# A change to a kernel

A Trainium2 kernel in raw Bass. Each change is traced through the code before it is run; then its result is given, and at the end why.

## The inputs

From the reference program:

~~~python
D_MODEL = 1024
BATCH = 1
SEQ = 1024
DEPTH = 1
DEC_BATCH = 8
DEC_SEQ = 8
PAST_LEN = 512
PAGE_SIZE = 128
DA_HEADS = 4
DA_HD = 64
DA_VD = 2 * DA_HD
DA_WIDTH = DA_HEADS * DA_VD
DA_QK = DA_HEADS * 2 * DA_HD
RW_HEADS = 8
RW_HD = 64
RW_WIDTH = RW_HEADS * RW_HD
RW_W_RANK = 64
RW_A_RANK = 64
RW_G_RANK = 128
RW_PROJ = 3 * RW_WIDTH + RW_W_RANK + RW_A_RANK + RW_G_RANK
RW_GN_EPS = 64e-5
MIX_WIDTH = DA_WIDTH + RW_WIDTH
IN_PROJ = 2 * DA_QK + DA_WIDTH + RW_PROJ
PEER_HEADS = 8
PEER_NKEYS = 128
PEER_EXPERTS = PEER_NKEYS * PEER_NKEYS
PEER_KD = 128
PEER_TOPK = 16
PEER_CHUNK = 128
ROPE_THETA = 10000.0
Q_BLOCK = 128
NORM_EPS = 1e-6
NEG_INF = -1e30
kernel_name = 'hybrid_diffattn_rwkv7_peer_step'
~~~

The reference program's inputs, by name, type and shape:

~~~text
x_prompt: float32 [1, 1024, 1024]
x_sample: float32 [8, 8, 1024]
cache_k: float32 [1, 40, 128, 4, 128]
cache_v: float32 [1, 40, 128, 4, 128]
state_wkv: float32 [1, 8, 8, 64, 64]
state_shift: float32 [1, 8, 1792]
page_table: int32 [8, 4]
attn_norm: float32 [1, 1024]
w_in: float32 [1, 1024, 3328]
w_out: float32 [1, 1024, 1024]
da_lambda_q1: float32 [1, 64]
da_lambda_k1: float32 [1, 64]
da_lambda_q2: float32 [1, 64]
da_lambda_k2: float32 [1, 64]
da_subln: float32 [1, 128]
rw_mu: float32 [1, 1792]
rw_w0: float32 [1, 512]
rw_w_up: float32 [1, 64, 512]
rw_a0: float32 [1, 512]
rw_a_up: float32 [1, 64, 512]
rw_g_up: float32 [1, 128, 512]
rw_k_k: float32 [1, 512]
rw_k_a: float32 [1, 512]
rw_r_k: float32 [1, 8, 64]
rw_ln_w: float32 [1, 512]
rw_ln_b: float32 [1, 512]
ffn_norm: float32 [1, 1024]
peer_wq: float32 [1, 1024, 2048]
peer_sub_keys: float32 [1, 8, 2, 128, 128]
peer_u: float32 [1, 16384, 1024]
peer_v: float32 [1, 16384, 1024]
final_norm: float32 [1024]
~~~

## The kernel

This version passes the check below. Parts that the changes do not touch are left out, as marked.

~~~python
from contextlib import ExitStack
import numpy as np
import concourse.bass as bass
from concourse import mybir
F32 = mybir.dt.float32
U32 = mybir.dt.uint32
I32 = mybir.dt.int32
ALU = mybir.AluOpType
ACT = mybir.ActivationFunctionType
AX_X = mybir.AxisListType.X
P = 128
D = 1024
KD = D // P
SEQ = 1024
PT = SEQ // P
NT = PT + 1
ROWS = NT * P
SB, ST = 8, 8
# ... lines 19 to 22 left out
H = 4
HD = 64
VD = 128
QK = H * 2 * HD
RH = 8
RD = 64
RW = RH * RD
RP = 3 * RW + 64 + 64 + 128
IN = 2 * QK + H * VD + RP
CH = 64
# ... lines 33 to 35 left out
LAM0 = 0.2
PH = 8
# ... lines 38 to 40 left out
class Chain:
    def __init__(self, eng, sem, start=0, carrier=None, first=0):
        self.eng, self.sem, self.n, self.carrier = eng, sem, start + first, carrier
    def __call__(self, ins):
        ins.then_inc(self.sem, 1)
        self.n = self.n + 1
        self.eng.wait_ge(self.sem, self.n)
        if self.carrier is not None:
            carry(self.eng, self.carrier)
class Mem:
    def __init__(self, nc, ctx, tag):
        self.nc, self.ctx, self.tag, self.sems = nc, ctx, tag, []
    def sb(self, name, shape, dt=F32):
        return self.ctx.enter_context(self.nc.sbuf_tensor(f"{self.tag}_{name}", shape, dt))
    def ps(self, name, shape, dt=F32):
        return self.ctx.enter_context(self.nc.psum_tensor(f"{self.tag}_{name}", shape, dt))
    def sem(self, name, from_zero=False):
        sem = self.nc.alloc_semaphore(f"{self.tag}_{name}")
        if not from_zero:
            self.sems.append(sem)
        return sem
    def prime(self):
        engines = (self.nc.sync, self.nc.gpsimd, self.nc.tensor, self.nc.scalar, self.nc.vector)
        for n, s in enumerate(self.sems):
# ... lines 65 to 78 left out
LAST = NT - 1
# ... lines 80 to 82 left out
NJ = P // 8
QUART = D // 4
PER = NJ * PH
# ... lines 86 to 89 left out
KEYS = PAST + ST
IG = 512
NG = (IN + IG - 1) // IG
NQ, NV = 2 * QK // IG, (2 * QK + H * VD) // IG
CW = 2 * QW
# ... lines 95 to 123 stand in the diff
        s = min((s for s in range(len(streams)) if at[s] < len(costs[s])), key=lambda s: spent[s] / left[s])
        spent[s], at[s] = spent[s] + costs[s][at[s]], at[s] + 1
        order.append(s)
# ... lines 127 to 143 stand in the diff
        order += [("T", c, 0), ("T", c, 1), ("R", c - 1, 0), ("R", c - 1, 1)]
    return order + [("R", 2 * PH - 1, 0), ("R", 2 * PH - 1, 1)]
def rows_of(t):
    return P if t < LAST else SROWS
def peer(nc, T):
    slots = [(t, j, h) for t in range(NT) for j in range(NJ if t < LAST else NJ // 2) for h in range(PH)]
# ... lines 150 to 168 stand in the diff
                yield from stage[kind](arg)
        for streams in FILL:
            open_ = [through(items) for items in streams]
            for s_ in merged(streams):
                next(open_[s_])
            for stream in open_:
                if next(stream, "end") != "end":
                    raise ValueError("steps are left over")
        front, choice = through([item for window in DURING for item in window]), None
        for n in range(TOTAL):
            t, k = n // PER, n % PER
            if k == 0 and t < LAST:
# ... lines 181 to 190 stand in the diff
        return next(i for i, tiles in enumerate(passes) if t in tiles)
    def units_before(tiles):
# ... lines 193 to 199 stand in the diff
        return sum(1 for _, n in ip_units[:units] if n >= NQ)
    def wk_evicted(u):
        half = wk_units[u][2]
        return half, sum(1 for v_ in wk_units[:u + 1] if v_[2] == half)
    def cols_of(n):
        return min(IG, IN - n * IG)
# ... lines 206 to 210 left out
    with ExitStack() as ctx:
        m = Mem(nc, ctx, "pe")
        ident = m.sb("ident", [P, P])
        st = m.sb("st", [P, 24])
        eps = m.sb("eps", [P, 2])
        iota = m.sb("iota", [P, TOPK])
        mod8 = m.sb("mod8", [P, 8])
        by8 = m.sb("by8", [P, NJ])
        lane = m.sb("lane", [P, 8])
        mod32 = m.sb("mod32", [P, 4, 32])
# ... lines 221 to 265 left out
        lam = m.sb("lam", [P, 4])
# ... lines 267 to 269 left out
        inv = m.sb("inv", [P, 4])
        hst = m.sb("hst", [P, 4, H])
        with ExitStack() as early:
            e = Mem(nc, early, "ip")
            ip_w = e.sb("w", [P, 2, KD, IG])
# ... lines 275 to 280 stand in the diff
                ip_xT = Mem(nc, inner, "ip").sb("xT", [P, MOST, KD, P])
            with ExitStack() as inner:
                i_ = Mem(nc, inner, "ip")
                wqT = i_.sb("wqT", [P, 2, D])
                wkc = i_.sb("wkc", [P, 2, KD, NK])
            e.sb("hold_x", [P, MOST, KD, P])
            with ExitStack() as inner:
                ip_o = Mem(nc, inner, "ip").sb("o", [P, 2, 3, IG])
# ... lines 289 to 299 left out
        with ExitStack() as early:
            e = Mem(nc, early, "tm")
# ... lines 302 to 310 left out
        with ExitStack() as early:
# ... lines 312 to 314 left out
                p = Mem(nc, inner, "tm").sb("p", [P, RP])
# ... lines 316 to 320 left out
            with ExitStack() as inner:
                i_ = Mem(nc, inner, "tm")
                X = i_.sb("X", [P, RH, CH])
# ... lines 324 to 337 left out
        with ExitStack() as early:
            e = Mem(nc, early, "at")
            lam_in = e.sb("lam_in", [P, 4, HD])
            lam_pr = e.sb("lam_pr", [P, 2, HD])
# ... lines 342 to 373 left out
        with ExitStack() as early:
# ... lines 375 to 386 left out
            with ExitStack() as inner:
                i_ = Mem(nc, inner, "tm")
# ... lines 389 to 404 left out
        with ExitStack() as early:
            ipB = Mem(nc, early, "ip").ps("B", [P, 3, 512])
        psO = m.ps("psO", [P, 4, QUART])
        psH = m.ps("psH", [P, 512])
        psW = m.ps("psW", [P, 512])
# ... lines 410 to 415 stand in the diff
        dve_chain = m.sem("dve_chain")
        gathered = [m.sem(f"gathered{b}") for b in range(NBUF)]
        f = sems("fg", """hn_in y_in gy_in pick_ready hnR_done hnR_ready gl_ready dotted gelu_done Z_ready v_used out_taken
            y_squared y_summed y_root y_ready y_stored""")
        c = sems("tk", """sc_read best_read below_ready exp_done idxE_ready idx_turned idx_ready gateE_ready gate_turned
            gate_ready""")
        ip = sems("ip", "x_in rope_in summed squared scaled turned xT done rotated copied split mu_in shift_in shifted shift_stored")
        ip_w_in = [m.sem(f"ip_w_in{i}") for i in range(2)]
        ip_stored = [m.sem(f"ip_stored{i}") for i in range(2)]
        wk = sems("wk", "keys_in done")
        wk_stored = [m.sem(f"wk_stored{i}") for i in range(2)]
        wk_out = [m.sem(f"wk_out{i}") for i in range(2)]
        s = sems("tm", """act_part dve_part p_in sstate_in lo_turned lora_done cum_done turned copied
            paired masked ml_ready x_done x_copied y_done t_ready sp_ready r_done r_copied sa_done sa_copied yy_done
            st_done state_ready big_ready y_centered y_squared y_sum y_root out_ready state_stored""")
        at = sems("at", """k_in q_in v_in lam_dots lam_exp turned copied scored
            max_ready exp_done A_ready A_turned AT_ready pv_done o_copied o_squared o_sums o_root o_ready
            page_in pidx_ready sconst_in kp_turned kp_copied ATs_done ATs_copied pickw_ready oT_copied""")
        kp_in = [m.sem(f"at_kp_in{i}") for i in range(2)]
        vp_in = [m.sem(f"at_vp_in{i}") for i in range(2)]
        vnew_in = [m.sem(f"at_vnew_in{i}") for i in range(2)]
        w_out_in = [m.sem(f"op_w_out_in{i}") for i in range(2)]
        op = sems("op", """h_in gf_in turned copied summed added h_stored squared root hn_ready
            hn_stored hn_turned hnT scores_done sc_copied""")
        wk_in = [m.sem(f"op_wk_in{i}") for i in range(2)]
# ... lines 441 to 445 left out
        def stored_of(units, i):
            return sum(48 if n >= NV else 16 for _, n in ip_units[i:units:2])
        def split_of(units):
            return sum(1 for _, n in ip_units[:units] if n >= NV)
        @block.sync
        def _(sp):
            def project_stored(tiles):
                unit = units_before(tiles) + NG * len(tiles)
                for i in range(2):
                    sp.wait_ge(ip_stored[i], stored_of(unit, i))
            def load_w(i):
                name, n = loads[i]
                cn = cols_of(n) if name == "w_in" else IG
                sp.dma_start(ip_w[:, i % 2, :, 0:cn], T[name].rearrange("(k p) n -> p k n", p=P)[:, :, n * IG:n * IG + cn]
                             ).then_inc(ip_w_in[i % 2], 16)
            def project(tiles):
                base, first = units_before(tiles), loads_before(tiles)
# ... lines 463 to 475 stand in the diff
                    if u and u % len(tiles) == 0:
                        i = first + u // len(tiles) - 1
                        if i + 2 < len(loads):
                            sp.wait_ge(ip["done"], base + u)
                            load_w(i + 2)
                    if u:
                        g_ = base + u - 1
                        t, n = ip_units[g_]
                        cn = cols_of(n)
                        if n < NQ:
                            sp.wait_ge(ip["rotated"], rotated_of(g_ + 1))
                            sp.dma_start(T["q" if n == 0 else "k_all"][rows(t), :], ip_o[:, g_ % 2, 0, :]
                                         ).then_inc(ip_stored[g_ % 2], 16)
                        else:
                            sp.wait_ge(ip["copied"], copied_of(g_ + 1))
                            at_ = slice((n - NV) * IG, (n - NV) * IG + cn)
                            sp.dma_start(T["v_all"][rows(t), :] if n < NV else T["p_all"][rows(t), at_],
                                         ip_o[:, g_ % 2, 0, 0:cn]).then_inc(ip_stored[g_ % 2], 16)
                        if n >= NV:
                            sp.wait_ge(ip["split"], split_of(g_ + 1))
                            for i, dst in enumerate((moved_rows, kept_rows)):
                                sp.dma_start(dst[rows(t), at_], ip_o[:, g_ % 2, 1 + i, 0:cn]).then_inc(ip_stored[g_ % 2], 16)
                    yield
# ... lines 499 to 509 stand in the diff
                    sp.dma_start(lam_in[:, n, :], T[name].partition_broadcast(P)).then_inc(const_in, 16)
                sp.dma_start(causal[:], T["causal"]).then_inc(const_in, 16)
                sp.dma_start(subln[:], T["da_subln"].partition_broadcast(P)).then_inc(const_in, 16)
                sp.dma_start(iota[:], T["iota16"].partition_broadcast(P)).then_inc(const_in, 16)
                sp.dma_start(mu[:], T["rw_mu"].partition_broadcast(P)).then_inc(ip["mu_in"], 16)
                sp.dma_start(p[0:SB, :], T["shift"]).then_inc(ip["shift_in"], 16)
                sp.wait_ge(set_up, 7)
                sp.dma_start(wa_0[0:1, :], T["rw_w0"].unsqueeze(0)).then_inc(tm_const_in, 16)
                sp.dma_start(wa_0[64:65, :], T["rw_a0"].unsqueeze(0)).then_inc(tm_const_in, 16)
                for n in vec:
                    sp.dma_start(vec[n][:], T["rw_" + n].partition_broadcast(P)).then_inc(tm_const_in, 16)
                sp.dma_start(wa_up[0:64, :], T["rw_w_up"]).then_inc(tm_const_in, 16)
                sp.dma_start(wa_up[64:128, :], T["rw_a_up"]).then_inc(tm_const_in, 16)
                sp.dma_start(g_up[:], T["rw_g_up"]).then_inc(tm_const_in, 16)
                for dst, n in ((eye[:], "eye"), (cum[:], "cum_p"), (tot[:, 0:4], "tot_p"), (tri[:], "tri_p"), (lev[:], "levels")):
                    sp.dma_start(dst, T[n]).then_inc(tm_const_in, 16)
            def fold_keys(_):
                for k in range(WK_STEPS):
                    u = k - 2
                    if 0 <= u < len(wk_units):
# ... lines 530 to 536 stand in the diff
                                sp.wait_ge(wk_out[i], n)
                            sp.dma_start(wk_rows.rearrange("(k p) n -> p k n", p=P)[:, :, c_ * NK:(c_ + 1) * NK],
                                         wkc[:, c_ % 2]).then_inc(wk_stored[c_ % 2], 16)
                    yield
            def load_p(t):
                project_stored(passes[pass_of(t)])
# ... lines 543 to 551 left out
                else:
# ... lines 553 to 557 left out
                    for dst, n in ((sstate, "state"), (seq_of, "seq_of"), (seq_row, "seq_row"), (cum, "cum_s"), (tot, "tot_s"),
                                   (tri, "tri_s")):
                        sp.dma_start(dst[:], T[n]).then_inc(s["sstate_in"], 16)
# ... lines 561 to 563 left out
            def mix_in_time(t):
                for k in TM_LABELS:
                    if k == 0 and t == 0:
                        sp.wait_ge(at["lam_dots"], 1)
                        sp.wait_ge(ip["shift_stored"], 16)
                        load_p(0)
                    if k == 2:
                        if t:
                            sp.wait_ge(op["scores_done"], NC * t)
# ... lines 573 to 595 left out
            def attend_sample():
                for dst, name in ((new_mask, "new_mask"), (coef, "coef"), (pickp, "pick"), (prow, "prow")):
                    sp.dma_start(dst[:], T[name]).then_inc(at["sconst_in"], 16)
# ... lines 599 to 648 left out
            def topk(t):
# ... lines 650 to 694 left out
        def _(pool):
            nc.gpsimd.memset(eps[:, 0:1], EPS).then_inc(set_up, 1)
            nc.gpsimd.memset(eps[:, 1:2], GN_EPS).then_inc(set_up, 1)
# ... lines 698 to 703 left out
                for _ in range(steps_of(("ip", tiles))):
# ... lines 705 to 714 left out
            def attend(t):
# ... lines 716 to 719 left out
                def pages_of(dst, src, sem, b):
                    for n in range(NPAGE):
                        pool.indirect_dma_start(dst[b % 2][:, n, :], None, T[src], bass.IndirectOffsetOnAxis(
                            ap=pidx[:, b * NPAGE + n:b * NPAGE + n + 1], axis=0)).then_inc(sem[b % 2], 16)
# ... lines 724 to 742 left out
            def topk(t):
                for _ in range(TOPK_STEPS):
                    yield
            def slot(n):
                t, j, h = slots[n]
                b = n % NBUF
                if n == 0:
                    for i in range(2):
                        pool.wait_ge(ip_stored[i], stored_of(NG * NT, i))
# ... lines 752 to 754 left out
                    pool.wait_ge(c["idx_ready"], t + 1)
                if n >= NBUF:
                    pool.wait_ge(f["v_used"], n - NBUF + 1)
                pool.indirect_dma_start(buf[b][:], None, T["experts"], bass.IndirectOffsetOnAxis(
                    ap=idx[:, t % 2, h * NJ + j:h * NJ + j + 1], axis=0)).then_inc(gathered[b], 16)
# ... lines 760 to 780 stand in the diff
                        last = nc.tensor.transpose(ipB[:, k // 4, k % 4 * P:(k % 4 + 1) * P], ip_x[:, k * P:(k + 1) * P], ident[:])
                        if k % 4 == 3:
                            last.then_inc(ip["turned"], 1)
                    yield
                    yield
                for u in range(NG * len(tiles) + 1):
                    for q_ in range(2):
                        if u < NG * len(tiles):
                            g_ = base + u
                            t, n = ip_units[g_]
                            i = first + u // len(tiles)
                            if q_ == 0:
                                if u < 3:
                                    pe.wait_ge(ip["xT"], 2 * (tiles[-1] + 1))
                                elif ip_units[g_ - 3][1] < NQ:
                                    pe.wait_ge(ip["rotated"], rotated_of(g_ - 2))
                                else:
                                    pe.wait_ge(ip["copied"], copied_of(g_ - 2))
                                pe.wait_ge(ip_w_in[i % 2], 16 * (i // 2 + 1))
                            for k in range(4 * q_, 4 * q_ + 4):
                                last = nc.tensor.matmul(ipB[:, g_ % 3, 0:cols_of(n)], ip_xT[:, tiles.index(t), k, :],
                                                        ip_w[:, i % 2, k, 0:cols_of(n)], start=(k == 0), stop=(k == KD - 1))
                            if q_ == 1:
                                last.then_inc(ip["done"], 1)
# ... lines 805 to 817 stand in the diff
                        if what == "T":
                            pe.wait_ge(ip_w_in[i % 2], 16 * (i // 2 + 1))
                            for k in range(4):
                                last = nc.tensor.transpose(ipB[:, u % 3, k * P:(k + 1) * P],
                                                           ip_w[:, i % 2, 4 * half + k, c_ % 4 * NK:(c_ % 4 + 1) * NK], ident[:])
                        else:
                            for v_ in (wk_units.index(("T", c_, 0)), wk_units.index(("T", c_, 1))):
                                i, n = wk_evicted(v_)
                                pe.wait_ge(wk_out[i], n)
                            for k in range(4):
                                d = 4 * half + k
                                last = nc.tensor.matmul(ipB[:, u % 3, k * NK:(k + 1) * NK], wqT[:, c_ % 2, d * P:(d + 1) * P],
                                                        keys[:, h, cc, :], start=True, stop=True)
                        last.then_inc(wk["done"], 1)
                    yield
            def from_state(n, pr, cp, bank, smp):
# ... lines 834 to 837 left out
                for i in range(2):
                    hp = slice(64 * i, 64 * i + 64)
                    dst = B[cp, 0, (4 * n + pr) * CH:(4 * n + pr + 1) * CH] if i else B[cp, bank, pr * P:pr * P + CH]
                    for b in range(SB):
                        nc.tensor.matmul(dst, big[hp, pr, b, :], sstate[hp, pr, b, :], start=(b == 0), stop=False,
                                         skip_group_check=True)
            def mix_in_time(t):
                if t == 0:
                    pe.wait_ge(tm_const_in, 16 * TM_CONSTS_IN)
                for t in (t,):
# ... lines 848 to 850 left out
                    for k in TM_LABELS:
# ... lines 852 to 884 left out
                        if k in (22, 23):
                            n = k - 22
                            pe.wait_ge(s["copied"], 4 * t + 4)
                            for h in range(RH):
                                hp = slice(64 * (h % 2), 64 * (h % 2) + 64)
                                for cc in range(G):
                                    tok = slice(cc * CH, (cc + 1) * CH)
                                    dst = B[cc * CH:(cc + 1) * CH, (1, 2, 3, 0)[2 * n + h % 2], (h // 2) * P:(h // 2 + 1) * P]
# ... lines 893 to 917 left out
                        if 48 <= k < 48 + 6 * G:
# ... lines 919 to 937 left out
                            if kc == 4:
# ... lines 939 to 950 left out
                                if not smp:
                                    for h in range(RH):
                                        hp = slice(64 * (h % 2), 64 * (h % 2) + 64)
                                        hc = slice(h * CH, (h + 1) * CH)
                                        dst = B[hp, 0, (h // 2) * RD:(h // 2 + 1) * RD]
# ... lines 956 to 1019 left out
            def attend_sample():
# ... lines 1021 to 1041 left out
                for k in range(SB_STEPS * (SB - 1) + SB_LONG):
                    for b in range(SB):
# ... lines 1044 to 1065 left out
                        if kb == 10:
# ... lines 1067 to 1070 left out
                            for h in range(H):
                                dst = B[:, 0, h * ST:(h + 1) * ST]
# ... lines 1073 to 1123 left out
            def topk(t):
# ... lines 1125 to 1140 left out
            def repeat_hn(g_, half):
                t, j, _ = slots[g_ * PH]
# ... lines 1143 to 1148 left out
            def sum_y(t):
                pe.wait_ge(f["y_squared"], 4 * (t + 1))
                pe.wait_ge(c["gate_ready"], min(t + 2, NT))
# ... lines 1152 to 1174 left out
                    sum_y(t - 1)
            run(slot, {"ip": project, "wk": fold_keys, "tm": mix_in_time, "at": attend, "op": project_out, "topk": topk})
            v_sum(TOTAL - 1)
            sum_y(LAST)
# ... lines 1179 to 1186 stand in the diff
                    yield
# ... lines 1188 to 1199 stand in the diff
                    if u:
                        g_ = base + u - 1
                        t, n = ip_units[g_]
# ... lines 1203 to 1210 stand in the diff
                for k in range(WK_STEPS):
                    u = k - 1
                    if 0 <= u < len(wk_units) and wk_units[u][2] == 0:
                        what, c_, _ = wk_units[u]
                        act.wait_ge(wk["done"], u + 1)
                        if what == "T":
                            nc.scalar.activation(wqT[:, c_ % 2, 0:512], ipB[:, u % 3, :], ACT.Copy).then_inc(wk_out[0], 1)
                        else:
                            act.wait_ge(wk_stored[c_ % 2], 16 * (c_ // 2))
                            nc.scalar.activation(wkc[:, c_ % 2, 0:4, :], ipB[:, u % 3, :].rearrange("p (k n) -> p k n", k=4),
                                                 ACT.Copy).then_inc(wk_out[0], 1)
                    yield
            def mix_in_time(t):
                for t in (t,):
# ... lines 1225 to 1227 left out
                    for k in TM_LABELS:
                        if k == 6:
                            act.wait_ge(s["dve_part"], ND * t + MIXED)
                            nc.scalar.activation(lo[0:R, 0:64], ps[0:R, 3 * W:3 * W + 64], ACT.Tanh)
                            nc.scalar.activation(lo[0:R, 64:128], ps[0:R, 3 * W + 64:3 * W + 128], ACT.Copy)
                            nc.scalar.activation(lo[0:R, 128:256], ps[0:R, 3 * W + 128:3 * W + 256], ACT.Tanh,
                                                 scale=0.5).then_inc(s["act_part"], 1)
                            act.wait_ge(s["act_part"], NA * t + LO_TANH)
                            nc.scalar.activation(lo[0:R, 128:256], lo[0:R, 128:256], ACT.Copy, bias=0.5,
                                                 scale=0.5).then_inc(s["act_part"], 1)
                        if k == 7:
                            act.wait_ge(s["dve_part"], ND * t + KK_SCALED)
                            nc.scalar.activation(e_in[0:R], kk[0:R], ACT.Square).then_inc(s["act_part"], 1)
                        if k == 9:
                            act.wait_ge(s["lo_turned"], t + 1)
                            nc.scalar.activation(loT[:, :, 0:R], B[:, 0, 0:256].rearrange("p (n t) -> p n t", n=2)[:, :, 0:R],
                                                 ACT.Copy).then_inc(s["act_part"], 1)
                            act.wait_ge(s["dve_part"], ND * t + KK_SUM)
                            nc.scalar.activation(hs[0:R, 1, :], hs[0:R, 0, :], ACT.Sqrt).then_inc(s["act_part"], 1)
                        if k == 11:
                            act.wait_ge(s["lora_done"], t + 1)
                            nc.scalar.activation(g[0:R], B[0:R, 3, :], ACT.Copy).then_inc(s["act_part"], 1)
                        if k == 12:
                            c_ = -0.5 * float(np.exp(-0.5))
                            nc.scalar.activation(z[0:R], B[0:R, 1, :], ACT.Tanh, scale=0.5)
                            nc.scalar.activation(da[0:R], B[0:R, 2, :], ACT.Tanh, scale=0.5).then_inc(s["act_part"], 1)
                            act.wait_ge(s["act_part"], NA * t + ZA_TANH)
                            nc.scalar.activation(lw[0:R], z[0:R], ACT.Copy, bias=c_, scale=c_)
                            nc.scalar.activation(da[0:R], da[0:R], ACT.Copy, bias=0.5, scale=0.5).then_inc(s["act_part"], 1)
                        if k == 15:
# ... lines 1258 to 1262 left out
                            nc.scalar.activation(ep[:, :, 0:NS], B[:, 1, 0:NPAIR * NS].rearrange("p (n k) -> p n k", n=NPAIR),
                                                 ACT.Exp).then_inc(s["act_part"], 1)
                        if k in (20, 21):
                            for n in ((0, 1) if k == 20 else (2, 3)):
                                dst = (qrT, bkT)[n // 2][:, n % 2, :, 0:R]
                                act.wait_ge(s["turned"], 4 * t + n + 1)
                                nc.scalar.activation(dst, B[:, (n + 1) % 4, :].rearrange("p (n t) -> p n t", n=NPAIR)[:, :, 0:R],
                                                     ACT.Copy).then_inc(s["copied"], 1)
# ... lines 1271 to 1288 left out
                        if k == 63:
                            act.wait_ge(s["y_sum"], t + 1)
                            nc.scalar.activation(hs[0:R, 4, :], hs[0:R, 3, :], ACT.Sqrt, bias=eps[0:R, 1:2],
                                                 scale=1.0 / RD).then_inc(s["y_root"], 1)
                        yield
            def attend(t):
# ... lines 1295 to 1297 left out
                for t in (t,):
                    n = (t + 1) * P
                    for k in range(AT_STEPS):
                        h, kh = (k - 7) // 8, (k - 7) % 8
                        u = t * H + h
                        if 7 <= k < 39:
                            if kh == 2:
                                for cc in range(2):
                                    act.wait_ge(at["max_ready"], 2 * u + cc + 1)
                                    nc.scalar.activation(prob[:, cc, 0:n], B[:, 2 * cc:2 * cc + 2, :].rearrange(
                                        "p b k -> p (b k)")[:, 0:n], ACT.Exp, bias=mx[:, cc:cc + 1],
                                        accum_out=sums[:, cc:cc + 1]).then_inc(at["exp_done"], 1)
# ... lines 1310 to 1324 left out
            def root(t, R):
                act.wait_ge(at["o_sums"], t + 1)
                nc.scalar.activation(hst[0:R, 1, :], hst[0:R, 0, :], ACT.Sqrt, bias=eps[0:R, 0:1],
                                     scale=1.0 / VD).then_inc(at["o_root"], 1)
            def attend_sample():
                for k in range(6):
                    yield
                for k in range(SB_STEPS * (SB - 1) + SB_LONG):
                    for b in range(SB):
# ... lines 1334 to 1339 left out
                        if kb == 6:
# ... lines 1341 to 1343 left out
                            nc.scalar.activation(sprob[:, PAST:KEYS], B[:, 3, 0:ST], ACT.Exp, bias=mx[:, 0:1],
                                                 accum_out=sums[:, 1:2]).then_inc(at["exp_done"], 1)
# ... lines 1346 to 1360 left out
            def project_out(t):
                R = rows_of(t)
                for k in range(OP_STEPS):
# ... lines 1364 to 1369 left out
                    if k == 15:
# ... lines 1371 to 1374 left out
                        nc.scalar.activation(st[0:R, 17:18], st[0:R, 16:17], ACT.Sqrt, bias=eps[0:R, 0:1],
                                             scale=1.0 / D).then_inc(op["root"], 1)
# ... lines 1377 to 1382 left out
                    if k >= 21 and k % 3 == 0 and (k - 21) // 3 < NC:
                        n_ = (k - 21) // 3
                        act.wait_ge(op["scores_done"], NC * t + n_ + 1)
                        if t:
                            act.wait_ge(c["sc_read"], PH * (t - 1) + 2 * n_ + 2)
                        nc.scalar.activation(scores[0:R, 2 * n_:2 * n_ + 2, :].rearrange("p h n -> p (h n)"), B[0:R, n_, :],
                                             ACT.Copy).then_inc(op["sc_copied"], 1)
                    yield
            def topk(t):
                for k in range(TOPK_STEPS):
                    if k == TOPK_STEPS - 5:
                        act.wait_ge(c["below_ready"], t + 1)
                        nc.scalar.activation(best[:], best[:], ACT.Exp).then_inc(c["exp_done"], 1)
                    yield
            def make_pick(g_):
                j = slots[g_ * PH][1]
                act.wait_ge(f["hnR_done"], 2 * g_)
                nc.scalar.activation(pick[:], ident[:, 8 * j:8 * j + 8].unsqueeze(2).broadcast_to([P, 8, TOPK]),
                                     ACT.Copy).then_inc(f["pick_ready"], 1)
            def repeat_hn(g_, half):
# ... lines 1403 to 1405 left out
                nc.scalar.activation(hnR[:, g_ % 2, half * 512:(half + 1) * 512], psH[:], ACT.Copy).then_inc(f["hnR_ready"], 1)
# ... lines 1407 to 1413 left out
            def root_y(t):
                act.wait_ge(f["y_summed"], t + 1)
                nc.scalar.activation(st[:, 8:12], psW[:, 0:4], ACT.Sqrt, bias=eps[:, 0:1],
                                     scale=1.0 / D).then_inc(f["y_root"], 1)
            def slot(n):
                t, j, h = slots[n]
                if n == 0:
                    act.wait_ge(const_in, 16 * CONSTS_IN)
# ... lines 1422 to 1437 left out
                nc.scalar.activation(Z[:, n % NZ, 24:32], gl[:, n // PH % 2, h, :], ACT.Copy,
                                     scale=gelu[:, col:col + 1]).then_inc(f["Z_ready"], 1)
# ... lines 1440 to 1443 left out
            junk = psW[:, 256:512]
            run(slot, {"ip": project, "wk": fold_keys, "tm": mix_in_time, "at": attend, "op": project_out, "topk": topk})
            norm_y(LAST)
            root_y(LAST)
# ... lines 1448 to 1487 stand in the diff
                        g_ = base + u - 1
                        t, n = ip_units[g_]
                        if n < NQ:
                            rope = ip_rope[:, tiles.index(t)]
                            cos = rope[:, 0:2, :].unsqueeze(1).broadcast_to([P, 2 * H, 2, 32])
                            src = ipB[:, g_ % 3, :].rearrange("p (h s d) -> p h s d", h=2 * H, s=2)
# ... lines 1494 to 1500 stand in the diff
                                sin = rope[:, 2 + half, :].unsqueeze(1).broadcast_to([P, 2 * H, 32])
                                last = nc.vector.tensor_tensor(sw[:, :, half, :], src[:, :, 1 - half, :], sin, ALU.mult)
                            chain(last)
                            dve.wait_ge(ip_stored[g_ % 2], stored_of(g_, g_ % 2))
                            nc.vector.tensor_tensor(ip_o[:, g_ % 2, 0, :], ip_turn[:, 0, :], ip_turn[:, 1, :], ALU.add
                                                    ).then_inc(ip["rotated"], 1)
                        if n >= NV:
                            cn, at_ = cols_of(n), (n - NV) * IG
                            src = ip_o[:, g_ % 2, 0, 0:cn]
                            dve.wait_ge(ip["copied"], copied_of(g_ + 1))
                            dve.wait_ge(ip["mu_in"], 16)
                            dve.wait_ge(ip_stored[g_ % 2], stored_of(g_, g_ % 2))
                            chain(nc.vector.tensor_tensor(ip_o[:, g_ % 2, 1, 0:cn], src, mu[:, at_:at_ + cn], ALU.mult))
# ... lines 1514 to 1519 stand in the diff
                    yield
            def fold_keys(_):
                for k in range(WK_STEPS):
                    u = k - 1
                    if 0 <= u < len(wk_units) and wk_units[u][2] == 1:
                        what, c_, _ = wk_units[u]
                        dve.wait_ge(wk["done"], u + 1)
                        if what == "T":
                            nc.vector.tensor_copy(wqT[:, c_ % 2, 512:1024], ipB[:, u % 3, :]).then_inc(wk_out[1], 1)
                        else:
                            dve.wait_ge(wk_stored[c_ % 2], 16 * (c_ // 2))
                            nc.vector.tensor_copy(wkc[:, c_ % 2, 4:8, :], ipB[:, u % 3, :].rearrange("p (k n) -> p k n", k=4)
# ... lines 1532 to 1537 left out
            def mix_in_time(t):
                if t == 0:
                    dve.wait_ge(tm_const_in, 16 * TM_CONSTS_IN)
                for t in (t,):
# ... lines 1542 to 1550 left out
                    for k in TM_LABELS:
                        if k == 3:
# ... lines 1553 to 1557 left out
                            nc.vector.tensor_tensor(ps[0:R], ps[0:R], p[0:R], ALU.add).then_inc(s["dve_part"], 1)
                        if k == 6:
                            dve.wait_ge(s["dve_part"], ND * t + MIXED)
                            if t:
                                dve.wait_ge(op["scores_done"], NC * t)
                            nc.vector.tensor_tensor(kk[0:R], ps[0:R, W:2 * W], vec["k_k"][0:R], ALU.mult).then_inc(s["dve_part"], 1)
                        if k == 8:
                            dve.wait_ge(s["act_part"], NA * t + KK_SQUARED)
                            nc.vector.reduce_sum(hs[0:R, 0, :], heads(e_in[0:R]), axis=AX_X).then_inc(s["dve_part"], 1)
# ... lines 1567 to 1832 left out
            def topk(t):
# ... lines 1834 to 1934 left out
            def spread_gate(g_):
                t, j, _ = slots[g_ * PH]
# ... lines 1937 to 1988 left out
    at = np.arange(P)
# ... lines 1990 to 2033 left out
    T, arrays = {}, {}
    for name, v in a.items():
        arrays[f"in_{name}"] = v
        T[name] = nc.dram_tensor(f"in_{name}", v.shape, mybir.dt.from_np(v.dtype), kind="ExternalInput").ap()
    for name, shape in OUTS.items():
        T[name] = nc.dram_tensor(f"out_{name}", shape, F32, kind="ExternalOutput").ap()
    for name, shape in SCRATCH.items():
        T[name] = nc.dram_tensor(f"scratch_{name}", shape, F32, kind="Internal").ap()
# ... lines 2042 to 2052 left out
~~~

## The check

Each version is built for the chip and then run in the instruction-level simulator with its race detector on. The run must end, and the outputs must be finite and agree with the reference within bounds. A version can fail by a data race, a semaphore race, a deadlock, NaN or inf, wrong values, a read of memory that it has not written, or a refusal by the build. The simulator fills memory that was never written with NaN and refuses most reads of bytes that still belong to an earlier tile.

## Change 1, to the kernel above

~~~diff
--- before.py
+++ after.py
@@ -95,29 +95,34 @@
 NC = PH * QW // CW
 MOST = 4
 FILL = (((("ip", (0,)),),),
-        ((("wk", None), ("ip", (1, 2))), (("tm", 0), ("at", 0))),
-        ((("ip", (3, 4)),), (("op", 0),)),
-        ((("ip", (5, 6, 7, 8)),), (("tm", 1), ("at", 1), ("op", 1)), (("topk", 0),)))
-DURING = tuple((("tm", t), ("at", t), ("op", t)) for t in range(2, NT))
-COST = {"ip": 2.4, "wk": 1.8, "tm": 1.8, "at": 1.8, "op": 1.8, "topk": 1.8}
+        ((("ip", (1, 2)), ("wk", None), ("ip", (3, 4))), (("tm", 0), ("at", 0), ("op", 0))),
+        ((("ip", (5, 6, 7, 8)),), (("tm", 1), ("at", 1)), (("topk", 0),)))
+WK_PASS = 2
+DURING = tuple((("op", t + 1), ("tm", t + 2), ("at", t + 2)) for t in range(LAST - 2))
+DURING += ((("op", LAST - 1), ("tm", LAST), ("at", LAST), ("op", LAST)),)
+COST = {"ip": 3.3, "wk": 1.1, "tm": 1.9, "at": 1.3, "op": 2.2, "topk": 1.8}
+COST_LAST_AT = 3.3
+LAST_OP_BY = 76
 TM_LABELS = tuple(k for k in range(66) if k not in (1, 4, 5, 13))
 AT_STEPS = 45
 SB_STEPS = 6
 SB_LONG = 12
 OP_STEPS = 32
 TOPK_STEPS = 8 * PH // 2 + 6
-TOPK_FROM, TOPK_TO = 60, 118
+TOPK_FROM, TOPK_FROM_LAST, TOPK_TO = 42, 80, 122
 WK_STEPS = 8 * PH + 3
 def steps_of(item):
     stage, arg = item
     if stage == "ip":
-        return 5 * len(arg) + 2 * (NG * len(arg) + 1)
+        return 3 * len(arg) + 2 * (NG * len(arg) + 1)
     if stage == "at":
         return AT_STEPS if arg < LAST else 11 + SB_STEPS * (SB - 1) + SB_LONG
     return {"wk": WK_STEPS, "tm": len(TM_LABELS), "op": OP_STEPS, "topk": TOPK_STEPS}[stage]
+def costs_of(items):
+    return [COST_LAST_AT if item == ("at", LAST) else COST[item[0]] for item in items for _ in range(steps_of(item))]
 def merged(streams):
-    left = [sum(COST[i[0]] * steps_of(i) for i in items) for items in streams]
-    costs = [[COST[i[0]] for i in items for _ in range(steps_of(i))] for items in streams]
+    costs = [costs_of(items) for items in streams]
+    left = [sum(c) for c in costs]
     spent, at = [0.0] * len(streams), [0] * len(streams)
     order = []
     while any(at[s] < len(costs[s]) for s in range(len(streams))):
@@ -127,17 +132,18 @@
     return order
 def pulls():
     plan = []
-    for t in range(LAST):
-        costs = [COST[item[0]] for item in (DURING[t] if t < len(DURING) else ()) for _ in range(steps_of(item))]
+    for t, items in enumerate(DURING):
+        costs = costs_of(items)
         total, spent, i = sum(costs), 0.0, 0
-        for k in range(PER):
+        length = PER if t < len(DURING) - 1 else PER + LAST_OP_BY
+        for k in range(length):
             n = 0
-            while i < len(costs) and spent + costs[i] <= total * min(1.0, (k + 1) / (PER - 2)) + 1e-6:
+            while i < len(costs) and spent + costs[i] <= total * min(1.0, (k + 1) / (length - 2)) + 1e-6:
                 spent, i, n = spent + costs[i], i + 1, n + 1
             plan.append(n)
         if i != len(costs):
             raise ValueError("steps are left over")
-    return plan
+    return plan + [0] * (LAST * PER - len(plan))
 def wk_order():
     order = [("T", 0, 0), ("T", 0, 1)]
     for c in range(1, 2 * PH):
@@ -150,19 +156,21 @@
     TOTAL = len(slots)
     passes = [item[1] for streams in FILL for items in streams for item in items if item[0] == "ip"]
     ip_units = [(t, n) for tiles in passes for n in range(NG) for t in tiles]
-    loads = [("w_in", n) for n in range(NG)] + [("peer_wq", n) for n in range(NC)]
-    loads += [("w_in", n) for _ in passes[1:] for n in range(NG)]
+    loads = [("w_in", n) for _ in passes[:WK_PASS] for n in range(NG)] + [("peer_wq", n) for n in range(NC)]
+    loads += [("w_in", n) for _ in passes[WK_PASS:] for n in range(NG)]
+    wk_first, wk_base = NG * WK_PASS, NG * sum(len(tiles) for tiles in passes[:WK_PASS])
     wk_units = wk_order()
     plan = pulls()
-    CONSTS_IN, TM_CONSTS_IN = 9, 15
+    FIRST_IN, CONSTS_IN, TM_CONSTS_IN = 2, 7, 15
     NA, ND = 9, 4
     LO_TANH, LO_READY, KK_SQUARED, LO_COPIED, KK_ROOT, G_COPIED, ZA_TANH, LW_READY, E_READY = range(1, 1 + NA)
     MIXED, KK_SCALED, KK_SUM, SCALED = range(1, 1 + ND)
     def begin(t):
         return min(t * PER, TOTAL)
-    def topk_pulls(k):
-        n = TOPK_TO - TOPK_FROM
-        return min(max(k + 1 - TOPK_FROM, 0), n) * TOPK_STEPS // n - min(max(k - TOPK_FROM, 0), n) * TOPK_STEPS // n
+    def topk_pulls(t, k):
+        first = TOPK_FROM if t < LAST - 1 else TOPK_FROM_LAST
+        n = TOPK_TO - first
+        return min(max(k + 1 - first, 0), n) * TOPK_STEPS // n - min(max(k - first, 0), n) * TOPK_STEPS // n
     def run(slot, stage):
         def through(items):
             for kind, arg in items:
@@ -181,10 +189,10 @@
                 choice = stage["topk"](t + 1)
             slot(n)
             if t < LAST:
-                for _ in range(topk_pulls(k)):
-                    next(choice)
                 for _ in range(plan[n]):
                     next(front)
+                for _ in range(topk_pulls(t, k)):
+                    next(choice)
         if next(front, "end") != "end":
             raise ValueError("steps are left over")
     def pass_of(t):
@@ -193,7 +201,7 @@
         return NG * sum(len(p_) for p_ in passes[:passes.index(tiles)])
     def loads_before(tiles):
         i = passes.index(tiles)
-        return NG * i + (NC if i else 0)
+        return NG * i + (NC if i >= WK_PASS else 0)
     def rotated_of(units):
         return sum(1 for _, n in ip_units[:units] if n < NQ)
     def copied_of(units):
@@ -275,6 +283,7 @@
             ip_x = e.sb("x", [P, D])
             ip_g = e.sb("g", [P, KD])
             ip_rope = e.sb("rope", [P, MOST, 4, 32])
+            ip_r = e.sb("r", [P, 3, NT])
             ip_turn = e.sb("turn", [P, 2, 512])
             mu = e.sb("mu", [P, RP])
             with ExitStack() as inner:
@@ -410,6 +419,7 @@
         B = m.ps("B", [P, 4, 512])
         def sems(tag, names):
             return {n: m.sem(f"{tag}_{n}") for n in names.split()}
+        first_in = m.sem("first_in")
         const_in = m.sem("const_in")
         tm_const_in = m.sem("tm_const_in")
         set_up = m.sem("set_up")
@@ -463,13 +473,15 @@
                 for i, t in enumerate(tiles):
                     if t:
                         sp.wait_ge(ip["turned"], 2 * t)
+                        sp.wait_ge(ip["summed"], t)
+                        sp.wait_ge(ip["scaled"], t)
                     if i == 0 and base:
                         sp.wait_ge(ip["rotated"], rotated_of(base))
                     sp.dma_start(ip_x[:], T["x"][rows(t), :]).then_inc(ip["x_in"], 16)
                     sp.dma_start(ip_rope[:, i], T["rope"][rows(t), :, :]).then_inc(ip["rope_in"], 16)
                     if t == 0:
                         constants()
-                    for _ in range(5):
+                    for _ in range(3):
                         yield
                 for u in range(NG * len(tiles) + 1):
                     yield
@@ -499,11 +511,12 @@
                 if base == 0:
                     sp.wait_ge(ip["shifted"], 1)
                     sp.dma_start(moved_shift, p[0:SB, :]).then_inc(ip["shift_stored"], 16)
+                if tiles == passes[WK_PASS - 1]:
                     project_stored(tiles)
                     sp.dma_start(keys[:], T["sub_keys"]).then_inc(wk["keys_in"], 16)
             def constants():
                 for dst, name in ((ident, "ident"), (ip_g, "attn_norm")):
-                    sp.dma_start(dst[:], T[name]).then_inc(const_in, 16)
+                    sp.dma_start(dst[:], T[name]).then_inc(first_in, 16)
                 load_w(0)
                 load_w(1)
                 for n, name in enumerate(("da_lambda_q1", "da_lambda_k1", "da_lambda_q2", "da_lambda_k2")):
@@ -530,7 +543,7 @@
                         what, c_, half = wk_units[u]
                         if what == "T" and half == 1 and c_ % 4 == 3:
                             sp.wait_ge(wk["done"], u + 1)
-                            load_w(NG + c_ // 4 + 2)
+                            load_w(wk_first + c_ // 4 + 2)
                         if what == "R" and half == 1:
                             for v_ in (u - 1, u):
                                 i, n = wk_evicted(v_)
@@ -760,21 +773,19 @@
             run(slot, {"ip": project, "wk": fold_keys, "tm": mix_in_time, "at": attend, "op": project_out, "topk": topk})
         @block.tensor
         def _(pe):
-            pe.wait_ge(const_in, 16 * CONSTS_IN)
+            pe.wait_ge(first_in, 16 * FIRST_IN)
             def project(tiles):
                 base, first = units_before(tiles), loads_before(tiles)
                 for i, t in enumerate(tiles):
                     yield
-                    yield
-                    yield
-                    pe.wait_ge(ip["scaled"], t + 1)
+                    pe.wait_ge(ip["x_in"], 16 * (t + 1))
                     if t:
                         pe.wait_ge(ip["xT"], 2 * t)
                     if i == 0 and base:
                         pe.wait_ge(ip["rotated"], rotated_of(base))
                         pe.wait_ge(ip["copied"], copied_of(base))
                         pe.wait_ge(ip["split"], split_of(base))
-                    if base and tiles == passes[1]:
+                    if tiles == passes[WK_PASS]:
                         for half in range(2):
                             pe.wait_ge(wk_out[half], len(wk_units) // 2)
                     for k in range(KD):
@@ -805,13 +816,12 @@
                         yield
             def fold_keys(_):
                 pe.wait_ge(wk["keys_in"], 16)
-                pe.wait_ge(ip["rotated"], rotated_of(NG))
-                pe.wait_ge(ip["copied"], copied_of(NG))
-                pe.wait_ge(ip["split"], split_of(NG))
+                pe.wait_ge(ip["rotated"], rotated_of(wk_base))
+                pe.wait_ge(ip["copied"], copied_of(wk_base))
                 for u in range(WK_STEPS):
                     if u < len(wk_units):
                         what, c_, half = wk_units[u]
-                        h, cc, i = c_ // 2, c_ % 2, NG + c_ // 4
+                        h, cc, i = c_ // 2, c_ % 2, wk_first + c_ // 4
                         if u >= 3:
                             v_, n = wk_evicted(u - 3)
                             pe.wait_ge(wk_out[v_], n)
@@ -1179,8 +1189,6 @@
         @block.scalar
         def _(act):
             act.wait_ge(set_up, 7)
-            act.wait_ge(at["lam_dots"], 1)
-            nc.scalar.activation(lam[:, 0:2], lam[:, 2:4], ACT.Exp).then_inc(at["lam_exp"], 1)
             def project(tiles):
                 base = units_before(tiles)
                 for i, t in enumerate(tiles):
@@ -1188,12 +1196,11 @@
                     act.wait_ge(ip["x_in"], 16 * (t + 1))
                     if i == 0 and base:
                         act.wait_ge(ip["rotated"], rotated_of(base))
-                    nc.scalar.activation(ip_turn[:].rearrange("p a b -> p (a b)"), ip_x[:], ACT.Square, accum_out=st[:, 0:1]).then_inc(ip["summed"], 1)
+                    nc.scalar.activation(ip_turn[:].rearrange("p a b -> p (a b)"), ip_x[:], ACT.Square, accum_out=ip_r[:, 0, t:t + 1]
+                                         ).then_inc(ip["summed"], 1)
                     act.wait_ge(ip["summed"], t + 1)
-                    nc.scalar.activation(st[:, 1:2], st[:, 0:1], ACT.Sqrt, bias=eps[:, 0:1],
+                    nc.scalar.activation(ip_r[:, 1, t:t + 1], ip_r[:, 0, t:t + 1], ACT.Sqrt, bias=eps[:, 0:1],
                                          scale=1.0 / D).then_inc(ip["squared"], 1)
-                    yield
-                    yield
                     yield
                     yield
                 for u in range(NG * len(tiles) + 1):
@@ -1203,8 +1210,12 @@
                         if n >= NQ:
                             act.wait_ge(ip["done"], g_ + 1)
                             act.wait_ge(ip_stored[g_ % 2], stored_of(g_, g_ % 2))
-                            nc.scalar.activation(ip_o[:, g_ % 2, 0, 0:cols_of(n)], ipB[:, g_ % 3, 0:cols_of(n)], ACT.Copy
-                                                 ).then_inc(ip["copied"], 1)
+                            act.wait_ge(ip["scaled"], t + 1)
+                            nc.scalar.activation(ip_o[:, g_ % 2, 0, 0:cols_of(n)], ipB[:, g_ % 3, 0:cols_of(n)], ACT.Copy,
+                                                 scale=ip_r[:, 2, t:t + 1]).then_inc(ip["copied"], 1)
+                    if base == 0 and u == NG:
+                        act.wait_ge(at["lam_dots"], 1)
+                        nc.scalar.activation(lam[:, 0:2], lam[:, 2:4], ACT.Exp).then_inc(at["lam_exp"], 1)
                     yield
                     yield
             def fold_keys(_):
@@ -1448,40 +1459,43 @@
         @block.vector
         def _(dve):
             dve.wait_ge(set_up, 7)
-            dve.wait_ge(const_in, 16 * CONSTS_IN)
+            dve.wait_ge(first_in, 16 * FIRST_IN)
             chain = Chain(dve, dve_chain)
-            nc.vector.reduce_sum(mod8[:], ident[:].rearrange("p (j i) -> p i j", i=8), axis=AX_X)
-            nc.vector.reduce_sum(by8[:], ident[:].rearrange("p (j i) -> p j i", i=8), axis=AX_X)
-            for x in range(4):
-                nc.vector.reduce_sum(mod32[:, x, :], ident[:].rearrange("p (x r) -> p r x", r=32), axis=AX_X)
-            chain(nc.vector.reduce_sum(lane[:], ident[:].rearrange("p (i k) -> p i k", i=8), axis=AX_X))
-            for i in range(2):
-                nc.vector.tensor_tensor_reduce(lam_pr[:, i, :], lam_in[:, 2 * i, :], lam_in[:, 2 * i + 1, :], 1.0,
-                                               0.0, ALU.mult, ALU.add, lam[:, 2 + i:3 + i])
-            nc.vector.memset(hst[:], 0.0).then_inc(at["lam_dots"], 1)
-            dve.wait_ge(at["lam_exp"], 1)
-            chain(nc.vector.tensor_tensor(lam[:, 2:3], lam[:, 1:2], lam[:, 0:1], ALU.subtract))
-            chain(nc.vector.tensor_scalar(lam[:, 3:4], lam[:, 2:3], LAM0, None, ALU.subtract))
+            def constants():
+                dve.wait_ge(const_in, 16 * CONSTS_IN)
+                nc.vector.reduce_sum(mod8[:], ident[:].rearrange("p (j i) -> p i j", i=8), axis=AX_X)
+                nc.vector.reduce_sum(by8[:], ident[:].rearrange("p (j i) -> p j i", i=8), axis=AX_X)
+                for x in range(4):
+                    nc.vector.reduce_sum(mod32[:, x, :], ident[:].rearrange("p (x r) -> p r x", r=32), axis=AX_X)
+                chain(nc.vector.reduce_sum(lane[:], ident[:].rearrange("p (i k) -> p i k", i=8), axis=AX_X))
+                for i in range(2):
+                    nc.vector.tensor_tensor_reduce(lam_pr[:, i, :], lam_in[:, 2 * i, :], lam_in[:, 2 * i + 1, :], 1.0,
+                                                   0.0, ALU.mult, ALU.add, lam[:, 2 + i:3 + i])
+                nc.vector.memset(hst[:], 0.0).then_inc(at["lam_dots"], 1)
+                dve.wait_ge(at["lam_exp"], 1)
+                chain(nc.vector.tensor_tensor(lam[:, 2:3], lam[:, 1:2], lam[:, 0:1], ALU.subtract))
+                chain(nc.vector.tensor_scalar(lam[:, 3:4], lam[:, 2:3], LAM0, None, ALU.subtract))
             def project(tiles):
                 base = units_before(tiles)
                 for i, t in enumerate(tiles):
-                    yield
-                    yield
-                    dve.wait_ge(ip["squared"], t + 1)
-                    chain(nc.vector.reciprocal(st[:, 2:3], st[:, 1:2]))
-                    nc.vector.tensor_scalar(ip_x[:], ip_x[:], st[:, 2:3], None, ALU.mult).then_inc(ip["scaled"], 1)
                     yield
                     yield
                     for half in range(2):
                         dve.wait_ge(ip["turned"], 2 * t + half + 1)
                         if i == 0 and base:
                             dve.wait_ge(ip["done"], base)
+                        if i == 0 and base >= wk_base:
                             for n in range(2):
                                 dve.wait_ge(wk_stored[n], 16 * PH)
                         nc.vector.tensor_tensor(ip_xT[:, i, 4 * half:4 * half + 4, :],
                                                 ipB[:, half, :].rearrange("p (k t) -> p k t", k=4),
                                                 ip_g[:, 4 * half:4 * half + 4].unsqueeze(2).broadcast_to([P, 4, P]),
                                                 ALU.mult).then_inc(ip["xT"], 1)
+                    dve.wait_ge(ip["squared"], t + 1)
+                    dve.wait_ge(ip["rope_in"], 16 * (t + 1))
+                    chain(nc.vector.reciprocal(ip_r[:, 2, t:t + 1], ip_r[:, 1, t:t + 1]))
+                    nc.vector.tensor_scalar(ip_rope[:, i].rearrange("p a d -> p (a d)"), ip_rope[:, i].rearrange("p a d -> p (a d)"),
+                                            ip_r[:, 2, t:t + 1], None, ALU.mult).then_inc(ip["scaled"], 1)
                     yield
                 for u in range(NG * len(tiles) + 1):
                     if u:
@@ -1494,7 +1508,7 @@
                             pr = ip_turn[:, 0, :].rearrange("p (h s d) -> p h s d", h=2 * H, s=2)
                             sw = ip_turn[:, 1, :].rearrange("p (h s d) -> p h s d", h=2 * H, s=2)
                             dve.wait_ge(ip["done"], g_ + 1)
-                            dve.wait_ge(ip["rope_in"], 16 * (tiles[-1] + 1))
+                            dve.wait_ge(ip["scaled"], tiles[-1] + 1)
                             dve.wait_ge(ip["rotated"], rotated_of(g_))
                             nc.vector.tensor_tensor(pr, src, cos, ALU.mult)
                             for half in range(2):
@@ -1514,6 +1528,7 @@
                             nc.vector.tensor_tensor(ip_o[:, g_ % 2, 2, 0:cn], src, ip_o[:, g_ % 2, 1, 0:cn], ALU.subtract
                                                     ).then_inc(ip["split"], 1)
                     if base == 0 and u == NG:
+                        constants()
                         dve.wait_ge(ip["shift_in"], 16)
                         nc.vector.tensor_tensor(p[0:SB, :], p[0:SB, :], mu[0:SB, :], ALU.mult).then_inc(ip["shifted"], 1)
                     yield
~~~

### Trace

1. The diff in order.
 - FILL, DURING, COST, TOPK and WK_PASS move `wk` behind pass (1,2), `op 0` beside `wk` and ip (3,4), and each `op` into a later window. `steps_of` for ip goes from 5 to 3 per tile.
 - `pulls`, `topk_pulls`, `loads`, `wk_first`, `wk_base` and `loads_before` follow. CONSTS_IN goes 9 to 7, and FIRST_IN=2 is new.
 - `ip_r` [P,3,NT] and semaphore `first_in` are new.
 - sp: added waits on `summed` and `scaled`; keys load moved; `load_w(wk_first+...)`.
 - PE transposes raw x and drops one `split` wait in fold_keys.
 - ACT: sums go to `ip_r`, eviction is scaled, the lam Exp moves to u == NG.
 - DVE: `constants()` is deferred, x scaling is replaced by scaling `ip_rope`, and the `wk_stored` wait gets a new condition.

2. Steps per tile. PE keeps one yield before the transposes and two after. DVE has two, then one. ACT has the one before its `x_in` wait and two after. sp has `range(3)`. All give 3, matching `3 * len(arg)`; pool uses `steps_of`. Streams stay aligned.

3. Weight loads. IN = 1024+512+1792 = 3328, so NG = 7. NC comes out as 4: sixteen c values at four per load. Pass 0 loads 0..8 ahead; 7 and 8 are w_in 0,1 of pass 1. Pass 1 has first = 7 and loads 9..15; 14 and 15 are peer_wq 0,1. fold_keys uses i = 14 + c_//4 and loads 16..19, of which 18,19 are w_in. `loads_before((3,4))` = 14+4 = 18 and the last pass gets 25; 32 loads in all. Slot parity i % 2 and count 16*(i//2+1) hold.

4. Does `op 0` meet folded keys that its engines have not yet issued? Stream 0: ip(1,2) has 6+30 = 36 steps, cost 118.8; wk has 67 steps, 73.7; ip(3,4) 118.8; total 311.3. Stream 1: tm 62 steps, 117.8; at 58.5; op 70.4; total 246.7. wk ends at 192.5/311.3 = 0.62 and op starts at 176.3/246.7 = 0.71. Every engine has issued wk before op 0. No backward wait from this merge.

5. Windows. DURING[0] is op 1, tm 2, at 2; DURING[5] is op 6, tm 7, at 7; DURING[6] is op 7, tm 8, at 8, op 8. The order tm t, at t, op t, tm t+1 is unchanged, so waits such as `scores_done, NC * t` look backwards. PER = 128. In a middle window op ends near k = 0.285*126 = 36, before topk starts at 42. In the last window length = 204, total = 70.4+117.8+65*3.3+70.4 = 473.1; op 7 ends near k = 30 of t = 6. All steps are out by k = 75 of t = 7, and topk 8 starts at 80. The plan is 7*128+76 entries plus zeros up to 1024, so `plan[n]` stays in range. Prefetches of later tiles in left-out slot lines cannot be checked.

6. WAR on `ip_x`. Readers are PE (transposes) and ACT (Square). sp waits `turned, 2*t` and `summed, t`. Both readers wait `x_in`, 16*(t+1). Closed, tile 1 needing turned 2 and summed 1.

7. Can two rope DMAs fill one count? The DMA page of the Trainium skill warns that two transfers in flight on one semaphore can satisfy a wait early. The new `sp.wait_ge(ip["scaled"], t)` comes before rope t, and `scaled` t follows DVE's `rope_in, 16*t`. One rope DMA is outstanding at most. `first_in` and `const_in` are awaited at full totals, 32 and 112: four lambdas, causal, subln, iota make 7.

8. `ip_turn`: ACT's Square writes it, then DVE's rotation. DVE waits `squared, t+1` for each tile before its u loop, and ACT waits `rotated_of(base)` at the next pass. Both directions are ordered.

9. `ip_r` producers: ACT writes column 0, waits `summed`, writes column 1, incs `squared`. DVE waits it, chains the reciprocal into column 2, then incs `scaled`. ACT waits `scaled, t+1` before `scale=ip_r[:, 2, t:t+1]`. A [P,1] scale on Copy is a form the ScalarE page allows. The chain wait matters because a same-engine read of a [P,1] scalar needs one on DVE.

10. Values. Row scaling commutes with x·g·W: q and k get r through cos and sin, all four parts of `ip_rope[:, i]` scaled once per load; v and p get r in the copy. DVE waits `scaled, tiles[-1]+1` before reading rope. Reloading rope waits for `rotated_of(base)` at i == 0. Same result as before to rounding.

11. Deferred constants: is there a cycle at u == NG? ACT first copies unit 6 (`copied`), then waits `lam_dots`. DVE does the split of unit 6, which needs that copy, `mu_in` and an older store, then `constants()`, incs `lam_dots`, waits `lam_exp`. sp waits `split` then `shifted`, both reachable. No cycle. Later sp loads come after `shifted`, thus after the lambda reads.

12. sp no longer calls `project_stored` after pass 0. Tile 0's reads come through `load_p(0)`, which calls it. `p` is rewritten only after `shift_stored, 16`. The keys load sits behind `project_stored((1,2))`.

13. `ip_xT` shares its place with `wqT` and `wkc` (8+8 KiB under 16 KiB). The evictions into these follow `wk["done"]`, after PE's earlier matmuls, which finish in program order. Going back, pass (3,4) has base = 21 = wk_base, so DVE waits both `wk_stored` at 16*PH, and PE waits both `wk_out`. Pass (1,2) needs only `done, 7`, as wk has not run.

14. ipB banks: fold_keys waits rotated and copied of 21 units, all readers of ipB. The dropped `split` wait counted DVE instructions that do not themselves read ipB. Units u >= 3 wait on eviction u-3. Banks are ordered.

15. `ip_r` adds 108 bytes and pushes the ip buffers along; what lies beyond them, and where `keys` sits, is in left-out lines and gives no printed fault. PE no longer waits `const_in`, but its printed reads need `ident`, under `first_in`.

16. Weighing. No printed line fails. The riskiest new access is ACT's scaled eviction reading `ip_r[:, 2, t]`, closed by `act.wait_ge(ip["scaled"], t + 1)`; next is the rope count, closed by sp's `scaled` wait. The residual risk lies in unseen prefetch points and placement. The forecast is a pass.

Verdict before the run: it passes the check (chance of passing: 77 in 100).

### Result

The version passed the check. It also gave the right result on a Trainium2 chip.

## Why change 1 passed

A near version failed with a semaphore race:

~~~text
SemaphoreRace: DVE (I-27372) waits for semaphore $141 pe_ip_rope_in >= 64, which can be met by SP (I-321) (incremented it to 64) and also by SP (I-325) (incremented it to 80): on hardware the wait may pass after either.
~~~

From that version to this one:

~~~diff
--- before.py
+++ after.py
@@ -475,4 +475,5 @@
                         sp.wait_ge(ip["turned"], 2 * t)
                         sp.wait_ge(ip["summed"], t)
+                        sp.wait_ge(ip["scaled"], t)
                     if i == 0 and base:
                         sp.wait_ge(ip["rotated"], rotated_of(base))
~~~

The weakest place is the semaphore `rope_in`. The old code waited for one count per pass, `dve.wait_ge(ip["rope_in"], 16 * (tiles[-1] + 1))`. That is the pass's full count, and the next pass's first load waits `rotated_of(base)`. The change scales `ip_rope` tile by tile, so DVE now waits for intermediate counts, `16 * (t + 1)`.

On sp, `turned` and `summed` show only that PE and ACT have used `ip_x`. Neither shows that DVE has passed its rope wait. The near version lacks `sp.wait_ge(ip["scaled"], t)`, and its message fits: for t = 3 DVE waits for 64, met by SP I-321, and SP I-325 brings the count to 80. With that line, the rope load of tile 4 needs `scaled` at 4, which DVE increments only after its wait for 64. So one rope DMA is outstanding at most.

The deciding rule is in the message: two increments could meet one wait. The DMA page agrees: engine completions of a later DMA on a shared semaphore can fill the count of an earlier one, so rope rows could be read stale. Such harm on a chip in the near version is not run.

Raw values of x now pass through the matmuls, and the row factor comes back through `ip_rope` and `scale=ip_r[:, 2, t:t + 1]`, each behind `scaled`.

The trace in hindsight. The forecast was right. Step 7 decided it: it names the warning about two transfers in flight on one semaphore and closes it with sp's `scaled` wait, the very line the near version lacks.

One detail is false: step 1 says that each `op` moves into a later window, but `op 8` stays in the last one, `DURING[6]`, as step 5 lists it. Nothing in the verdict rests on this. The other steps hold. The recount agrees: 36 and 67 steps, 0.62 against 0.71, 473.1, 32 loads, `wk_base` 21, 972 planned entries padded to 1024.

Step 3 took `NC` = 4 from the load arithmetic; the printed lines give it too, since `NC = PH * QW // CW` with `CW = 2 * QW` is `PH // 2`, whatever the left-out `QW` is. Steps 5 and 15 left open the prefetches in unseen slot lines and the placement of `keys` and of the shifted buffers. The check's pass settles both for the simulator, and the chip run gave the right result.

To carry over. When a change replaces the wait for a pass's full DMA count by a wait per tile on the same semaphore, check that the issuing queue holds the next DMA until the consumer has passed the previous wait, or until it has itself waited for the previous DMA's full count. Waits for other readers of a buffer loaded alongside need not show that.
